# A change to a kernel

A Trainium2 kernel in raw Bass. Each change is traced through the code before it is run; then its result is given, and at the end why.

## The inputs

From the reference program:

~~~python
D_MODEL = 1024
BATCH = 1
SEQ = 256
DEPTH = 1
RNN_WIDTH = 512
RNN_BLOCKS = 8
RNN_BLOCK = RNN_WIDTH // RNN_BLOCKS
RNN_CONV = 4
RG_C = 8.0
NSA_HEADS = 8
NSA_KV_HEADS = 2
HEAD_DIM = 64
NSA_GROUP = NSA_HEADS // NSA_KV_HEADS
NSA_WIDTH = NSA_HEADS * HEAD_DIM
KV_WIDTH = NSA_KV_HEADS * HEAD_DIM
N_NSA_BRANCHES = 3
CMP_LEN = 32
CMP_STRIDE = 16
CMP_HIDDEN = 128
SEL_LEN = 64
SEL_TOPK = 16
WINDOW = 512
Q_BLOCK = 128
SC_WIDTH = 512
SC_CONV = 3
N_MIXERS = 3
N_GROUPS = 4
EXPERTS_PER_GROUP = 8
N_EXPERTS = N_GROUPS * EXPERTS_PER_GROUP
EXPERT_HIDDEN = 256
TOPK_IN_GROUP = 2
IN_SPLITS = (RNN_WIDTH, RNN_WIDTH, NSA_WIDTH) + (KV_WIDTH,) * 6 + (NSA_HEADS * N_NSA_BRANCHES,) + (SC_WIDTH,) * 3 + (N_MIXERS * D_MODEL,)
IN_WIDTH = sum(IN_SPLITS)
RMS_EPS = 1e-6
NEG_INF = -1e30
FORCE_SCORE = 1e6
kernel_name = 'hybrid_rglru_nsa_shortconv_hmoe'
~~~

The reference program's inputs, by name, type and shape:

~~~text
x: float32 [1, 256, 1024]
mix_norm: float32 [1, 1024]
w_in: float32 [1, 1024, 6936]
rnn_conv_w: float32 [1, 4, 512]
rnn_conv_b: float32 [1, 512]
rg_wa: float32 [1, 8, 64, 64]
rg_ba: float32 [1, 8, 64]
rg_wx: float32 [1, 8, 64, 64]
rg_bx: float32 [1, 8, 64]
rg_lambda: float32 [1, 512]
cmp_pe: float32 [1, 2, 32, 64]
cmp_w1: float32 [1, 2, 2048, 128]
cmp_b1: float32 [1, 2, 128]
cmp_w2: float32 [1, 2, 128, 64]
cmp_b2: float32 [1, 2, 64]
q_norm: float32 [1, 64]
k_norm: float32 [1, 3, 64]
sc_conv_w: float32 [1, 3, 512]
w_rnn_out: float32 [1, 512, 1024]
w_nsa_out: float32 [1, 512, 1024]
w_sc_out: float32 [1, 512, 1024]
w_out: float32 [1, 1024, 1024]
ffn_norm: float32 [1, 1024]
router_group_w: float32 [1, 1024, 4]
router_group_b: float32 [1, 4]
router_expert_w: float32 [1, 1024, 32]
router_expert_b: float32 [1, 32]
exp_w_gate: float32 [1, 32, 1024, 256]
exp_w_up: float32 [1, 32, 1024, 256]
exp_w_down: float32 [1, 32, 256, 1024]
~~~

## The kernel

This version passes the check below. Parts that the changes do not touch are left out, as marked.

~~~python
from contextlib import ExitStack
import numpy as np
import concourse.bass as bass
from concourse import mybir
fp32 = mybir.dt.float32
f32r = mybir.dt.float32r
i32 = mybir.dt.int32
ALU = mybir.AluOpType
ACT = mybir.ActivationFunctionType
AX = mybir.AxisListType
P = 128
S, D = 256, 1024
TT = S // P
KD = D // P
W4 = 512
CT = W4 // P
HD = 64
HEADS, GROUPS = 8, 2
HG = HEADS // GROUPS
NCMP, CL, CS = 15, 32, 16
LP = CL // 2
RNN_TAPS, SC_TAPS = 4, 3
NEG = -1e30
EPS = 1e-6
E, EG = 32, 4
NG = E // EG
F = 256
SLOTS = 32
MAXR = S // SLOTS
RING = 3
NLOAD = 6
NDOUBLE = 3
SLOT = 4096
CB = 512
C_RX, C_RY, C_Q, C_KC, C_KSL, C_KWN, C_SB, C_SC, C_SH, C_MG = (
    0, 512, 1024, 1536, 1792, 2048, 2328, 2840, 3352, 3864)
KVA = C_KWN - C_KC
KVB = C_SB - C_KWN
BR = (0, 2, 1)
LOADS = (["q", "kva", "kvb", "rx", "cmp", "ry", "sb", "sc", "sh"]
         + [f"{x}{b}" for b in BR for x in ("ga", "gb", "w")] + ["wo0", "wo1"])
LI = {n: i for i, n in enumerate(LOADS)}
UNITS = [(0, 0), (1, 0), (0, 1), (1, 1)]
def fills_of_unit(u):
    tt = UNITS[u][1]
    return [f"pt{u}_{br}{sb}" for br in range(2) for sb in range(tt + 1)] + [f"ptc{u}", f"o{u}"]
FILLS = ([f"xT{i}" for i in range(4)] + ["q0", "q1", "kva0", "kva1", "kvb0", "kvb1", "kc", "vc", "par", "rx0", "rx1",
# ... lines 48 to 54 left out
FI = {n: i for i, n in enumerate(FILLS)}
SPLIT = ["q", "kva", "kvb", "rx", "ry", "sb", "sc", "sh", "ga0", "gb0", "ga2", "gb2", "ga1", "gb1", "wo0", "wo1"]
SI = {n: 2 * i for i, n in enumerate(SPLIT)}
KH = KD // 2
MADE = {n: (f"{n}0", f"{n}1") for n in SPLIT[:8]}
MADE.update({n: (f"{n}_0", f"{n}_1") for n in SPLIT[8:14]})
MADE.update(wo0=("wo0", "wo1"), wo1=("wo2", "wo3"))
LAST_USE = {"cmp": "hid", **{f"w{b}": f"p{b}_3" for b in BR}}
# ... lines 63 to 67 left out
NROWS = _at
KR = 36
def trunk(nc, x, mix_norm, w_in, rnn_conv_w, rnn_conv_b, rg_wa, rg_ba, rg_wx, rg_bx, rg_lambda,
# ... lines 71 to 75 left out
    with ctx:
        def sb(name, shape, dt=fp32):
            return ctx.enter_context(nc.sbuf_tensor(name, shape, dt))
        def sem(name):
            return ctx.enter_context(nc.semaphore(name))
        ring = sb("ring", [P, RING, SLOT])
        split = ExitStack()
        with split:
            def sb_split(name, shape):
                return split.enter_context(nc.sbuf_tensor(name, shape, f32r))
# ... lines 86 to 105 left out
        b2 = sb("b2", [NCMP, 2, HD])
        rw = sb("rw", [P, KD, KR])
        rb = sb("rb", [P, KR])
        small = sb("small", [P, P])
# ... lines 110 to 114 left out
        def part(area, at, shape):
            n = int(np.prod(shape))
            v = area[:, at:at + n]
            names = "abcd"[:len(shape)]
            return v.rearrange(f"p ({' '.join(names)}) -> p {' '.join(names)}", **dict(zip(names, shape)))
        CTS = CT * S
# ... lines 121 to 158 left out
        x1 = part(a_sc, 0, (TT, D))
        x2T = gate[:].rearrange("p a n -> p (a n)").rearrange("p (k s) -> p k s", k=KD)
        xg = yT[:, 1].rearrange("p c s -> p (c s)").rearrange("p (k s) -> p k s", k=KD)
        o_sb = yT[:, 2].rearrange("p c s -> p (c s)")
        posx = part(a_att, 2 * SLOT, (TT, MAXR * E + EG))
        combx = part(a_att, 2 * SLOT + 640, (TT, MAXR * E + EG))
        hot = part(a_moe, 0, (TT, EG, SLOTS))
        hotw = part(a_moe, 256, (TT, EG, SLOTS))
        hotT = part(a_moe, 512, (TT, P))
        hs = part(a_moe, 768, (F,))
        h = part(a_moe, 1024, (F,))
        hT = part(a_moe, 1280, (2, P))
        lg = part(a_rnn, SLOT, (TT, KR))
        rt = part(a_rnn, SLOT + 80, (12, TT, E))
        rs = part(a_rnn, SLOT + 860, (12, TT))
        psum = ctx.enter_context(nc.psum_tensor("psum", [P, 8, 512], fp32))
        def bank(n):
            return psum[:, FI[n] % 4, :]
        def bank3(n, a, b):
            return bank(n)[:, 0:a * b].rearrange("p (a b) -> p a b", a=a)
        s_ps = [psum[:, b:b + 2, :].rearrange("p a (h s) -> p h a s", h=2) for b in (4, 6)]
        y_ps = psum[:, 0:4, :]
        xo = psum[:, 4:6, :]
        h_ps = psum[:, 6, :]
        t_ps = psum[:, 7, :]
        slot_full = [sem(f"slot_full{i}") for i in range(RING)]
        even_full = [sem(f"even_full{i}") for i in range(NLOAD)]
        odd_full = [sem(f"odd_full{i}") for i in range(NDOUBLE)]
        hi_ready, lo_ready, half_used, xh_ready = map(sem, ("hi_ready", "lo_ready", "half_used", "xh_ready"))
        bank_full = sem("bank_full")
        bank_free = [sem(f"bank_free{i}") for i in range(4)]
        x_loaded = [sem(f"x_loaded{t}") for t in range(TT)]
        gain_loaded, rows_loaded, small_loaded, x_again = map(sem, (
            "gain_loaded", "rows_loaded", "small_loaded", "x_again"))
        ident_ready, consts, pads = sem("ident_ready"), sem("consts"), sem("pads")
        dve_chain, act_chain, pool_chain = sem("dve_chain"), sem("act_chain"), sem("pool_chain")
        x_squares, x_mean, x_root, x_normed = map(sem, ("x_squares", "x_mean", "x_root", "x_normed"))
        qk_mean, qk_root, qk_normed = map(sem, ("qk_mean", "qk_root", "qk_normed"))
        lam_ready, lam_exp, lru_scale = map(sem, ("lam_ready", "lam_exp", "lru_scale"))
        u_ready, r_tanh, th_ready, negth_ready, root_ready = map(sem, (
            "u_ready", "r_tanh", "th_ready", "negth_ready", "root_ready"))
        cx_ready, kc_mean, kc_root, kc_normed = map(sem, ("cx_ready", "kc_mean", "kc_root", "kc_normed"))
        sc_shifted, sc_exped, pc_ready = map(sem, ("sc_shifted", "sc_exped", "pc_ready"))
        scores_full, scores_maxed, scores_exped, probs_ready = map(sem, (
            "scores_full", "scores_maxed", "scores_exped", "probs_ready"))
        y_rnn_ready, y_sc_ready, merged_ready = map(sem, ("y_rnn_ready", "y_sc_ready", "merged_ready"))
        x2_squares, x2_mean, x2_root, x2_normed = map(sem, (
            "x2_squares", "x2_mean", "x2_root", "x2_normed"))
        g_shifted, g_exped, m_shifted, m_exped, picks_ready, rounds_ready = map(sem, (
            "g_shifted", "g_exped", "m_shifted", "m_exped", "picks_ready", "rounds_ready"))
        kpair_done, down_done, gather_done, hotT_done, hT_done, scatter_done = map(sem, (
            "kpair_done", "down_done", "gather_done", "hotT_done", "hT_done", "scatter_done"))
        hot_ready, hotw_ready, silu_done, h_ready, hT_copied, hotT_copied = map(sem, (
            "hot_ready", "hotw_ready", "silu_done", "h_ready", "hT_copied", "hotT_copied"))
        xg_act, xg_dve, o_act, o_dve, y_ready, stored = map(sem, (
            "xg_act", "xg_dve", "o_act", "o_dve", "y_ready", "stored"))
        def copies(name):
            return 2 if name in ("cmp",) else 1
        def slot_count(name):
            i = LI[name]
            return 16 * sum(copies(LOADS[j]) for j in range(i % RING, i + 1, RING))
        def place(j, odd_group):
            return (odd[j][:, :], odd_full[j]) if odd_group and j < NDOUBLE else (even[j], even_full[j])
        def loaded(eng, name):
            eng.wait_ge(slot_full[LI[name] % RING], slot_count(name))
        def slot(name):
            return ring[:, LI[name] % RING, :]
        def full(eng, name):
            eng.wait_ge(bank_full, FI[name] + 1)
        def freed(ins, name):
            ins.then_inc(bank_free[FI[name] % 4], 1)
        def used(eng, name):
            if name in SI:
                eng.wait_ge(lo_ready, SI[name] + 2)
            else:
                full(eng, LAST_USE[name])
        def half_free(eng, n):
            if n >= 2:
                name, hf = SPLIT[(n - 2) // 2], n % 2
                if hf:
                    full(eng, MADE[name][1])
                else:
                    eng.wait_ge(half_used, (n - 2) // 2 + 1)
        def half_of(n):
            name, hf = SPLIT[n // 2], n % 2
            w = KH * {"kvb": KVB}.get(name, CB)
            return slot(name)[:, hf * w:(hf + 1) * w], w
        def bc(ap, shape):
            return ap.to_broadcast(shape)
        block = ctx.enter_context(nc.Block())
        wg_v = exp_w_gate[0].rearrange("(g e) (p k) f -> g p e (k f)", e=EG, p=P)
        wu_v = exp_w_up[0].rearrange("(g e) (p k) f -> g p e (k f)", e=EG, p=P)
        wd_v = exp_w_down[0].rearrange("(g e) (p c) n -> g p e c n", e=EG, p=P)
        win_v = w_in[0].rearrange("(k p) n -> p k n", p=P)
        @block.sync
        def _(sp):
            def columns(name, c0, n):
                dst = slot(name)[:, 0:KD * n].rearrange("p (k n) -> p k n", k=KD)
                sp.dma_start(dst, win_v[:, :, c0:c0 + n]).then_inc(slot_full[LI[name] % RING], 16)
            def whole(name, w):
                dst = slot(name)[:, :].rearrange("p (k n) -> p k n", k=CT)
                sp.dma_start(dst, w[0].rearrange("(k p) n -> p k n", p=P)).then_inc(slot_full[LI[name] % RING], 16)
            def experts(g, j, odd_group=False):
                dst, is_full = place(j, odd_group)
                if j < 4:
                    dst = dst.rearrange("p (m e n) -> p m e n", m=2, e=EG)
                    for m, w in enumerate((wg_v, wu_v)):
                        src = w[g][:, :, j * 2 * F:(j + 1) * 2 * F] if isinstance(g, int) else \
                            w[bass.ds(g, 1), :, :, j * 2 * F:(j + 1) * 2 * F].rearrange("g p e n -> p (g e) n")
                        sp.dma_start(dst[:, m], src).then_inc(is_full, 16)
                else:
                    dst = dst.rearrange("p (e c n) -> p e c n", e=EG, c=2)
                    for c in range(2):
                        lo = (j - 4) * CB
                        src = wd_v[g][:, :, c, lo:lo + CB] if isinstance(g, int) else \
                            wd_v[bass.ds(g, 1), :, :, c, lo:lo + CB].rearrange("g p e n -> p (g e) n")
                        sp.dma_start(dst[:, :, c, :], src).then_inc(is_full, 16)
            for t in range(TT):
                sp.dma_start(tok[:, t, :], x[0, t * P:(t + 1) * P, :]).then_inc(x_loaded[t], 16)
            for i, name in enumerate(LOADS):
                if name == "ga1":
                    full(sp, "p0_3")
                    experts(0, 2)
                elif name == "w1":
                    full(sp, "o3")
                    experts(0, 0)
# ... lines 285 to 287 left out
                if name == "q":
                    columns(name, C_Q, CB)
                elif name == "kva":
                    columns(name, C_KC, KVA)
                elif name == "kvb":
                    columns(name, C_KWN, KVB)
                elif name == "cmp":
                    for kv in range(2):
                        dst = slot(name)[:, kv * LP * P:(kv + 1) * LP * P].rearrange("p (l n) -> p l n", l=LP)
                        sp.dma_start(dst, cmp_w1[0, kv].rearrange("(l p) n -> p l n", p=P)
                                     ).then_inc(slot_full[i % RING], 16)
                elif name in ("rx", "ry", "sb", "sc", "sh"):
                    columns(name, dict(rx=C_RX, ry=C_RY, sb=C_SB, sc=C_SC, sh=C_SH)[name], CB)
                elif name[0] == "g":
                    columns(name, C_MG + int(name[2]) * D + (name[1] == "b") * CB, CB)
                elif name[0:2] == "wo":
                    dst = slot(name)[:, :].rearrange("p (k n) -> p k n", k=KD)
                    sp.dma_start(dst, w_out[0].rearrange("(k p) n -> p k n", p=P)[:, :, int(name[2]) * CB:][:, :, 0:CB]
                                 ).then_inc(slot_full[i % RING], 16)
                else:
                    whole(name, (w_rnn_out, w_nsa_out, w_sc_out)[int(name[1])])
            for j, name in ((3, "w1"), (4, "wo0"), (5, "wo1")):
# ... lines 310 to 312 left out
            for j in range(NDOUBLE):
                experts(1, j, True)
            def reload(g, it, odd_group, js):
                for j in js:
                    if j < NDOUBLE:
                        sp.wait_ge(kpair_done, it * 4 + (j - 7))
                    elif j < 4:
                        sp.wait_ge(kpair_done, it * 4 + (j - 3))
                    else:
                        sp.wait_ge(down_done, it * 2 + (j - 5))
                    experts(g, j, odd_group)
            reload(1, 1, True, range(NDOUBLE, NLOAD))
            with sp.Fori(1, NG // 2) as i:
                for b in range(2):
# ... lines 327 to 335 left out
            for i in range(4):
                sp.wait_ge(y_ready, i + 1)
                t, hf = i // 2, i % 2
                sp.dma_start(out[0, t * P:(t + 1) * P, hf * CB:(hf + 1) * CB], x1[:, t, hf * CB:(hf + 1) * CB]
                             ).then_inc(stored, 16)
            sp.wait_ge(stored, 64)
        @block.gpsimd
        def _(pool):
            g = nc.gpsimd
            n = [0]
            def step(ins):
                n[0] += 1
                ins.then_inc(pool_chain, 1)
            def settle():
                pool.wait_ge(pool_chain, n[0])
# ... lines 351 to 360 left out
            def rows(name, src, c0=0, c1=P):
                r = ROWS[name]
                g.dma_start(prow[r:r + src.shape[0], c0:c1], src).then_inc(rows_loaded, 16)
# ... lines 364 to 382 left out
            step(g.memset(ones[:], 1.0))
            step(g.iota(iot[:], pattern=[[1, SLOTS]], base=0, channel_multiplier=0, allow_small_or_imprecise_dtypes=True))
            step(g.iota(desc[:], pattern=[[-1, E]], base=E, channel_multiplier=0, allow_small_or_imprecise_dtypes=True))
            step(g.iota(thr[:], pattern=[[SLOTS, MAXR]], base=0, channel_multiplier=0, allow_small_or_imprecise_dtypes=True))
            settle()
            g.memset(rxp[:, :, 0:3], 0.0).then_inc(consts, 1)
            step(g.memset(wbd[:], 0.0))
            settle()
            for i, w in enumerate((rg_wa, rg_wx)):
                for hh in range(2):
                    g.dma_start(wbd[hh * HD:(hh + 1) * HD, i, :, hh * HD:(hh + 1) * HD],
                                w[0].rearrange("(c h) i j -> h i c j", h=2)[hh]).then_inc(small_loaded, 16)
            g.dma_start(w2[:], cmp_w2[0].rearrange("v p d -> p v d")).then_inc(small_loaded, 16)
            g.dma_start(b2[:], cmp_b2[0].partition_broadcast(NCMP)).then_inc(small_loaded, 16)
            g.dma_start(rw[:, :, 0:4], router_group_w[0].rearrange("(p k) e -> p k e", p=P)).then_inc(small_loaded, 16)
            g.dma_start(rw[:, :, 4:KR], router_expert_w[0].rearrange("(p k) e -> p k e", p=P)).then_inc(small_loaded, 16)
            g.dma_start(rb[:, 0:4], router_group_b[0].partition_broadcast(P)).then_inc(small_loaded, 16)
            g.dma_start(rb[:, 4:KR], router_expert_b[0].partition_broadcast(P)).then_inc(small_loaded, 16)
            g.memset(zp[:, :, 0:2], 0.0).then_inc(pads, 1)
            g.memset(vbd[:], 0.0).then_inc(pads, 1)
            g.memset(pc[:], 0.0).then_inc(pads, 1)
        N_ROWDMA, N_SMALLDMA = 12, 10
        @block.scalar
        def _(act):
            a = nc.scalar
            act.dma_start(gain[:], mix_norm[0].partition_broadcast(P)).then_inc(gain_loaded, 16)
            done = [0]
            def splits(upto):
                for n in range(done[0], upto):
                    if n % 2 == 0:
                        loaded(act, SPLIT[n // 2])
                    half_free(act, n)
                    src, w = half_of(n)
                    a.copy(wh[:, n % 2, 0:w], src).then_inc(hi_ready, 1)
                done[0] = max(done[0], upto)
            for t in range(TT):
                act.wait_ge(x_loaded[t], 16)
                a.activation(gate[:, 2 * t:2 * t + 2, :].rearrange("p k s -> p (k s)"), tok[:, t, :], ACT.Square,
                             accum_out=small[:, t:t + 1]).then_inc(x_squares, 1)
            act.wait_ge(x_mean, 1)
            a.activation(small[:, 4:6], small[:, 2:4], ACT.Sqrt).then_inc(x_root, 1)
            for i in range(4):
                full(act, f"xT{i}")
                a.copy(xh[:, 4 * (i // 2):4 * (i // 2) + 4, (i % 2) * P:(i % 2 + 1) * P],
                       bank3(f"xT{i}", 4, P)).then_inc(xh_ready, 1)
            splits(3)
            for t in range(TT):
                full(act, f"q{t}")
                freed(a.copy(q_sb[:, t, :], bank(f"q{t}")), f"q{t}")
            splits(5)
            for t in range(TT):
                name = f"kva{t}"
                full(act, name)
                for j in range(2):
                    a.copy(kdup[:, t, :, j, :], bank(name)[:, 0:256].rearrange("p (c d) -> p c d", d=HD))
                freed(a.copy(kvs[:, t, :], bank(name)[:, 256:512]), name)
            splits(7)
            for t in range(TT):
                name = f"kvb{t}"
# ... lines 442 to 444 left out
            splits(8)
            for i, name in enumerate(("kc", "vc")):
                full(act, name)
                freed(a.copy(kcv[:, i], bank3(name, 2, S)), name)
# ... lines 449 to 471 left out
            act.wait_ge(lru_scale, 1)
            for gname, dst, col in (("r", rg, 40), ("i", ig, 44)):
                for i in range(2):
                    name = f"{gname}{i}"
                    full(act, name)
                    for c in range(2):
                        ct = 2 * i + c
                        ins = a.activation(dst[:, ct, :], bank3(name, 2, S)[:, c, :], ACT.Tanh, scale=0.5,
                                           bias=small[:, col + ct:col + ct + 1])
                    freed(ins, name)
            act.wait_ge(bank_free[FI["r1"] % 4], FI["r1"] // 4 + 1)
            splits(13)
            for ct in range(CT):
                ins = a.activation(rg[:, ct, :], rg[:, ct, :], ACT.Tanh, scale=small[:, 48 + ct:49 + ct],
                                   bias=small[:, 48 + ct:49 + ct])
            ins.then_inc(th_ready, 1)
            def exps(n):
                tt = UNITS[n][1]
                w = P * (tt + 1)
                for br in range(2):
                    act.wait_ge(scores_maxed, 2 * n + br + 1)
                    for hh in range(HG):
                        ins = a.activation(s_sb[:, br, hh, 0:w], s_sb[:, br, hh, 0:w], ACT.Exp,
                                           bias=nm[:, br, hh:hh + 1], accum_out=l_sb[:, br, hh:hh + 1])
                    ins.then_inc(scores_exped, 1)
            def turned(n):
                tt = UNITS[n][1]
                for sbk in range(tt + 1):
                    name = f"pt{n}_0{sbk}"
                    full(act, name)
                    freed(a.copy(pT[:, 0, sbk], bank3(name, HG, P)), name)
                full(act, f"ptc{n}")
                freed(a.copy(pTc[:], bank(f"ptc{n}")[:, 0:P]), f"ptc{n}")
            def output(n):
                g, tt = UNITS[n]
                full(act, f"o{n}")
                freed(a.copy(yT[:, 1, 2 * g:2 * g + 2, tt * P:(tt + 1) * P], bank3(f"o{n}", 2, P)), f"o{n}")
            def gates(b, half):
                if b != BR[0]:
                    last = f"p{BR[BR.index(b) - 1]}_{2 * half + 1}"
                    act.wait_ge(bank_free[FI[last] % 4], FI[last] // 4 + 1)
                for t in range(TT):
                    name = f"g{'ab'[half]}{b}_{t}"
                    full(act, name)
                    freed(a.activation(gate[:, 2 * half + t, :], bank(name), ACT.Tanh, scale=0.5), name)
# ... lines 517 to 562 left out
            for i in range(4):
                full(act, f"mT{i}")
                a.mul(xh[:, 4 * (i // 2):4 * (i // 2) + 4, (i % 2) * P:(i % 2 + 1) * P],
                      bank3(f"mT{i}", 4, P), 0.5).then_inc(xh_ready, 1)
            splits(32)
            a.activation(small[:, 92:93], small[:, 4:5], ACT.Sqrt)
# ... lines 569 to 592 left out
                a.copy(hT[:], t_ps[:, 0:2 * P].rearrange("p (c s) -> p c s", c=2)).then_inc(hT_copied, 1)
                act.wait_ge(down_done, it * 2 + 1)
                a.copy(o_sb[:, 0:CB], xo[:, 0, :]).then_inc(o_act, 1)
        @block.vector
        def _(dve):
            v = nc.vector
            n = [0]
            last = [None]
            def do(ins):
                n[0] += 1
                ins.then_inc(dve_chain, 1)
                last[0] = (dve_chain, n[0])
            def signal(ins, s, value):
                ins.then_inc(s, 1)
                last[0] = (s, value)
            def free(ins, name):
                freed(ins, name)
                last[0] = (bank_free[FI[name] % 4], FI[name] // 4 + 1)
            def settle():
                dve.wait_ge(*last[0])
            def chain(ins):
                do(ins)
                settle()
            done = [0]
            def splits(upto):
                for m in range(done[0], upto):
                    dve.wait_ge(hi_ready, m + 1)
                    half_free(dve, m)
                    src, w = half_of(m)
                    signal(v.tensor_tensor(wl[:, m % 2, 0:w], src, wh[:, m % 2, 0:w].bitcast(fp32), ALU.subtract),
                           lo_ready, m + 1)
                done[0] = max(done[0], upto)
            def col(name, i=0, rows=slice(0, P)):
                return pcol[rows, ROWS[name] + i:ROWS[name] + i + 1]
            dve.wait_ge(x_squares, 2)
            signal(v.tensor_scalar(small[:, 2:4], small[:, 0:2], 1.0 / D, EPS, ALU.mult, ALU.add), x_mean, 1)
            settle()
            dve.wait_ge(x_root, 1)
            chain(v.reciprocal(small[:, 6:8], small[:, 4:6]))
            dve.wait_ge(gain_loaded, 16)
            for t in range(TT):
                signal(v.scalar_tensor_tensor(tok[:, t, :], tok[:, t, :], small[:, 6 + t:7 + t], gain[:],
                                              ALU.mult, ALU.mult), x_normed, t + 1)
            for i in range(4):
                dve.wait_ge(xh_ready, i + 1)
                c = slice(4 * (i // 2), 4 * (i // 2) + 4), slice((i % 2) * P, (i % 2 + 1) * P)
                free(v.tensor_tensor(xl[:, c[0], c[1]], bank3(f"xT{i}", 4, P), xh[:, c[0], c[1]].bitcast(fp32),
                                     ALU.subtract), f"xT{i}")
            splits(4)
            def wait_freed(eng, name):
                eng.wait_ge(bank_free[FI[name] % 4], FI[name] // 4 + 1)
            wait_freed(dve, "q1")
            heads = q_sb[:].rearrange("p t (h d) -> p (t h) d", d=HD)
            chain(v.tensor_tensor(sqs[:], q_sb[:], q_sb[:], ALU.mult))
            chain(v.tensor_reduce(ssq[:, :, 0:8], sqs[:].rearrange("p t (h d) -> p t h d", d=HD), AX.X, ALU.add))
            splits(6)
            for i, kk in enumerate((kvs, kvw)):
                wait_freed(dve, ("kva1", "kvb1")[i])
                if i:
                    splits(7)
                chain(v.tensor_tensor(sqs[:, :, 0:P], kk[:, :, 0:P], kk[:, :, 0:P], ALU.mult))
                chain(v.tensor_reduce(ssq[:, :, 8 + 2 * i:10 + 2 * i],
                                      sqs[:, :, 0:P].rearrange("p t (h d) -> p t h d", d=HD), AX.X, ALU.add))
# ... lines 656 to 669 left out
            for kv in range(2):
                for j in range(2):
                    r = slice(j * HD, (j + 1) * HD)
                    for hi in range(2):
                        src = kcv[r, kv].rearrange("p g (m l j) -> p j l g m", m=CS, j=2)[:, j, :, :, hi:hi + NCMP]
                        lo = hi * 8
                        pe = pcol[r, ROWS["pe"] + kv * LP + lo:ROWS["pe"] + kv * LP + lo + 8]
                        ins = v.tensor_tensor(
                            cx[r, kv, lo:lo + 8, :].rearrange("p l (g n) -> p l g n", g=GROUPS), src,
                            bc(pe.unsqueeze(2).unsqueeze(3), [HD, 8, GROUPS, NCMP]), ALU.add)
                        if kv == 1 and j == 1 and hi == 1:
                            signal(ins, cx_ready, 1)
                        else:
                            do(ins)
            splits(9)
# ... lines 685 to 687 left out
            do(v.tensor_tensor(hv, hv, bc(sq12[:, :, 0:HEADS].unsqueeze(3), [P, TT, HEADS, HD]), ALU.mult))
            for br, kk in enumerate((kvs, kvw)):
                for j in range(2):
                    c = HEADS + 2 * br
                    ins = v.tensor_tensor(kd[:, br, :, :, j * HD:(j + 1) * HD],
                                          kk[:, :, 0:P].rearrange("p t (g d) -> p t g d", d=HD),
                                          bc(sq12[:, :, c:c + 2].unsqueeze(3), [P, TT, GROUPS, HD]), ALU.mult)
                    if br == 1 and j == 1:
                        signal(ins, qk_normed, 1)
                    else:
                        do(ins)
            for t in range(TT):
                full(dve, f"qT{t}")
                free(v.tensor_scalar(qT[:, :, t * P:(t + 1) * P], bank3(f"qT{t}", CT, P), small[:, 60:61], None,
                                     ALU.mult), f"qT{t}")
            for i, name in enumerate(("kTs", "kTw")):
                full(dve, name)
                free(v.tensor_scalar(kT[:, i], bank3(name, GROUPS, S), col("kn", 1 + i), None, ALU.mult), name)
            splits(10)
            wait_freed(dve, "rx1")
            for k in range(RNN_TAPS):
                for ct in range(CT):
                    src = rxp[:, ct, k:k + S]
                    wk = col("cw", k * CT + ct)
                    if k == 0:
                        ins = v.tensor_scalar(u[:, ct, :], src, wk, col("cb", ct), ALU.mult, ALU.add)
                    else:
                        ins = v.scalar_tensor_tensor(u[:, ct, :], src, wk, u[:, ct, :], ALU.mult, ALU.add)
# ... lines 716 to 732 left out
            def maxima(n):
                tt = UNITS[n][1]
                w = P * (tt + 1)
                for br in range(2):
                    dve.wait_ge(scores_full, 2 * n + br + 1)
                    if n:
                        full(dve, f"ptc{n - 1}")
                    chain(v.tensor_tensor(s_sb[:, br].rearrange("p (h a) s -> p h a s", a=2)[:, :, :, 0:w],
                                          s_ps[br][:, :, :, 0:w],
                                          bc(cmask[:, 2 * P - w:2 * P].unsqueeze(1).unsqueeze(1), [P, 2, 2, w]), ALU.add))
                    signal(v.tensor_reduce(nm[:, br, :], s_sb[:, br, :, 0:w], AX.X, ALU.max, negate=True),
                           scores_maxed, 2 * n + br + 1)
            def probs(n):
                g, tt = UNITS[n]
                w = P * (tt + 1)
                for br in range(2):
                    dve.wait_ge(scores_exped, 2 * n + br + 1)
                    chain(v.reciprocal(l_sb[:, br, :], l_sb[:, br, :]))
                    gb = ngs[:, tt, :].rearrange("p (h b) -> p h b", b=3)[:, g * HG:(g + 1) * HG, br + 1]
                    chain(v.tensor_tensor(l_sb[:, br, :], l_sb[:, br, :], gb, ALU.mult))
                    signal(v.tensor_tensor(s_sb[:, br, :, 0:w], s_sb[:, br, :, 0:w],
                                           bc(l_sb[:, br, :].unsqueeze(2), [P, HG, w]), ALU.mult),
                           probs_ready, 2 * n + br + 1)
            def turned(n):
                tt = UNITS[n][1]
                for sbk in range(tt + 1):
                    name = f"pt{n}_1{sbk}"
                    full(dve, name)
                    free(v.tensor_copy(pT[:, 1, sbk], bank3(name, HG, P)), name)
# ... lines 762 to 900 left out
            for i in range(4):
                dve.wait_ge(xh_ready, 4 + i + 1)
                c = slice(4 * (i // 2), 4 * (i // 2) + 4), slice((i % 2) * P, (i % 2 + 1) * P)
                free(v.scalar_tensor_tensor(xl[:, c[0], c[1]], bank3(f"mT{i}", 4, P), 0.5,
# ... lines 905 to 931 left out
            def rtv(i, m=E):
                return rt[:, i, :, 0:m]
            def wide(ap, m):
                return bc(ap.unsqueeze(2), [P, TT, m])
            def first(values, top, m, key, dst):
                chain(v.tensor_tensor(rtv(key, m), values, wide(rs[:, top, :], m), ALU.is_equal))
                chain(v.tensor_tensor(rtv(key, m), rtv(key, m), bc(desc[:, 0:m].unsqueeze(1), [P, TT, m]), ALU.mult))
                chain(v.tensor_reduce(rs[:, 11, :], rtv(key, m), AX.X, ALU.max))
                chain(v.tensor_tensor(rtv(dst, m), rtv(key, m), wide(rs[:, 11, :], m), ALU.is_equal))
# ... lines 941 to 949 left out
            def by_group(ap):
                return ap.rearrange("p t (g e) -> p t g e", g=4)
            chain(v.tensor_tensor(by_group(rtv(5)), by_group(el), bc(rtv(3, 4).unsqueeze(3), [P, TT, 4, 8]), ALU.mult))
            chain(v.tensor_tensor(by_group(rtv(5)), by_group(rtv(5)), bc(rtv(4, 4).unsqueeze(3), [P, TT, 4, 8]), ALU.add))
            chain(v.tensor_reduce(rs[:, 5, :], rtv(5), AX.X, ALU.max))
            first(rtv(5), 5, E, 6, 7)
            chain(v.scalar_tensor_tensor(rtv(5), rtv(7), 2 * NEG, rtv(5), ALU.mult, ALU.add))
            chain(v.tensor_reduce(rs[:, 6, :], rtv(5), AX.X, ALU.max))
            signal(v.tensor_tensor(rs[:, 7, :], rs[:, 6, :], rs[:, 5, :], ALU.subtract), m_shifted, 1)
            first(rtv(5), 6, E, 6, 8)
            signal(v.tensor_tensor(rtv(9), rtv(7), rtv(8), ALU.add), picks_ready, 1)
            dve.wait_ge(m_exped, 1)
# ... lines 962 to 985 left out
            def one_hot(c, value):
                signal(v.tensor_tensor(hot[:], bc(iot[:].unsqueeze(1).unsqueeze(1), [P, TT, EG, SLOTS]),
                                       bc(posx[:, :, c].unsqueeze(3), [P, TT, EG, SLOTS]), ALU.is_equal),
                       hot_ready, value)
            def one_hot_weighted(c, value):
                settle()
                signal(v.tensor_tensor(hotw[:], hot[:], bc(combx[:, :, c].unsqueeze(3), [P, TT, EG, SLOTS]), ALU.mult),
                       hotw_ready, value)
            one_hot(slice(0, EG), 1)
            one_hot_weighted(slice(0, EG), 1)
            chain(v.tensor_reduce(small[0:1, 112:113], small[0:1, 104:112], AX.X, ALU.add))
            signal(v.tensor_copy(nrounds[:], small[0:1, 112:113]), rounds_ready, 1)
# ... lines 998 to 1013 left out
            for i in range(4):
                t, hf = i // 2, i % 2
                if i == 0:
                    dve.wait_ge(scatter_done, nr * (2 * NG))
                c = slice(hf * CB, (hf + 1) * CB)
                v.tensor_tensor(x1[:, t, c], y_ps[:, i, :], x1[:, t, c], ALU.add).then_inc(y_ready, 1)
        @block.tensor
        def _(pe):
            t_ = nc.tensor
            def open_(name):
                n = FI[name]
                if n >= 4:
                    pe.wait_ge(bank_free[n % 4], n // 4)
            def close(ins, name):
                ins.then_inc(bank_full, 1)
            def wait_freed(name):
                pe.wait_ge(bank_free[FI[name] % 4], FI[name] // 4 + 1)
            def view(name, k, n):
                return slot(name)[:, 0:k * n].rearrange("p (k n) -> p k n", k=k)
            def by_tokens(name, w, t, c0, n, lhs, k_n=KD):
                dst = bank(name)[:, 0:n]
                for k in range(k_n):
                    ins = t_.matmul(dst, lhs[:, k, t * P:(t + 1) * P], w[:, k, c0:c0 + n], start=k == 0, stop=k == k_n - 1)
                return ins
            def split_block(load, channels=False, turned=None):
                names = MADE[load]
                n = {"kvb": KVB}.get(load, CB)
                for hf in range(2):
                    m = SI[load] + hf
                    if turned:
                        wait_freed(f"{turned}{2 * hf}")
                        wait_freed(f"{turned}{2 * hf + 1}")
                    pe.wait_ge(hi_ready, m + 1)
                    pe.wait_ge(lo_ready, m + 1)
                    whv, wlv = (t[:, m % 2, 0:KH * n].rearrange("p (k n) -> p k n", k=KH) for t in (wh, wl))
                    for i, name in enumerate(names):
                        if hf == 0:
                            open_(name)
                        for c in range(2 if channels else 1):
                            for k in range(KH):
                                kk = hf * KH + k
                                first, final = kk == 0 and c == 0, kk == KD - 1
                                if channels:
                                    dst = bank(name)[:, c * S:(c + 1) * S]
                                    cols = slice((2 * i + c) * P, (2 * i + c + 1) * P)
                                    pairs = ((whv[:, k, cols], xh[:, kk, :]), (whv[:, k, cols], xl[:, kk, :]),
                                             (wlv[:, k, cols], xh[:, kk, :]))
                                else:
                                    dst = bank(name)[:, 0:n]
                                    cols = slice(i * P, (i + 1) * P)
                                    pairs = ((xh[:, kk, cols], whv[:, k, :]), (xh[:, kk, cols], wlv[:, k, :]),
                                             (xl[:, kk, cols], whv[:, k, :]))
                                for q, (lhs, rhs) in enumerate(pairs):
                                    ins = t_.matmul(dst, lhs, rhs, start=first and q == 0, stop=final and q == 2,
                                                    skip_group_check=channels)
                        if hf == 1:
                            close(ins, name)
                    if hf == 0:
                        ins.then_inc(half_used, 1)
            pe.wait_ge(ident_ready, 1)
            def turn_tokens(names, ready=None, by_half=True):
                for i, name in names:
                    t, k0 = (i % 2, 4 * (i // 2)) if by_half else (i // 2, 4 * (i % 2))
                    if ready is not None:
                        ready(i)
                    open_(name)
                    for k in range(4):
                        ins = t_.transpose(bank(name)[:, k * P:(k + 1) * P], tok[:, t, (k0 + k) * P:(k0 + k + 1) * P],
                                           ident[:, :])
                    close(ins, name)
            turn_tokens([(i, f"xT{i}") for i in range(4)], lambda i: pe.wait_ge(x_normed, i % 2 + 1))
            split_block("q", turned="xT")
            split_block("kva")
            split_block("kvb")
            wait_freed("kva1")
            for i, name in enumerate(("kc", "vc")):
                open_(name)
                for g in range(GROUPS):
                    for t in range(TT):
                        ins = t_.transpose(bank(name)[:, g * S + t * P:g * S + (t + 1) * P],
                                           kdup[:, t, i * GROUPS + g].rearrange("p j d -> p (j d)"), ident[:, :])
                close(ins, name)
            pe.wait_ge(consts, 1)
            pe.wait_ge(rows_loaded, 16 * N_ROWDMA)
            open_("par")
            close(t_.transpose(bank("par")[:, 0:P], prow[:, :], ident[:, :]), "par")
            split_block("rx", channels=True)
            pe.wait_ge(qk_normed, 1)
            for t in range(TT):
                open_(f"qT{t}")
                for c in range(CT):
                    ins = t_.transpose(bank(f"qT{t}")[:, c * P:(c + 1) * P], q_sb[:, t, c * P:(c + 1) * P], ident[:, :])
                close(ins, f"qT{t}")
            for br, name in enumerate(("kTs", "kTw")):
                open_(name)
                for g in range(GROUPS):
                    for t in range(TT):
                        ins = t_.transpose(bank(name)[:, g * S + t * P:g * S + (t + 1) * P], kd[:, br, t, g, :],
                                           ident[:, :])
                close(ins, name)
            loaded(pe, "cmp")
            pe.wait_ge(cx_ready, 1)
            open_("hid")
            w1 = slot("cmp")[:, :].rearrange("p (v l n) -> p v l n", v=2, l=LP)
            for kv in range(2):
                for lp in range(LP):
                    ins = t_.matmul(bank("hid")[:, kv * 32:kv * 32 + 30], w1[:, kv, lp, :], cx[:, kv, lp, :],
                                    start=lp == 0, stop=lp == LP - 1)
            close(ins, "hid")
            def scores(n):
                g, tt = UNITS[n]
                w = P * (tt + 1)
                for br in range(2):
                    if n:
                        pe.wait_ge(scores_maxed, 2 * n + br - 1)
                    for hh in range(HG):
                        hd = g * HG + hh
                        r = slice((hd % 2) * HD, (hd % 2 + 1) * HD)
                        ins = t_.matmul(s_ps[br][:, hh // 2, hh % 2, 0:w], qT[r, hd // 2, tt * P:(tt + 1) * P], kT[r, br, g, 0:w],
                                        start=True, stop=True)
                    ins.then_inc(scores_full, 1)
            split_block("ry", channels=True)
            wait_freed("kTw")
            wait_freed("hid")
            scores(0)
            pe.wait_ge(small_loaded, 16 * N_SMALLDMA)
            open_("cmp2")
            for kv in range(2):
                for g in range(GROUPS):
                    c0 = (kv * GROUPS + g) * HD
                    ins = t_.matmul(bank("cmp2")[0:NCMP, c0:c0 + HD], hid[:, kv, g * NCMP:(g + 1) * NCMP], w2[:, kv, :],
                                    start=True, stop=True)
            close(ins, "cmp2")
            pe.wait_ge(u_ready, 1)
            for i, gname in enumerate("ri"):
                for hf in range(2):
                    name = f"{gname}{hf}"
                    open_(name)
                    for c in range(2):
                        ct = 2 * hf + c
                        ins = t_.matmul(bank(name)[:, c * S:(c + 1) * S], wbd[:, i, ct, :], u[:, ct, :],
                                        start=True, stop=True)
                    close(ins, name)
            split_block("sb", channels=True)
            pe.wait_ge(kc_normed, 1)
            open_("kcT")
            for g in range(GROUPS):
                ins = t_.transpose(bank("kcT")[:, g * 16:g * 16 + NCMP], kcd[0:NCMP, g, :], ident[0:NCMP, 0:NCMP])
            close(ins, "kcT")
            split_block("sc", channels=True)
            wait_freed("kcT")
            for a in range(2):
# ... lines 1166 to 1207 left out
            def gates(b, half):
                split_block(f"g{'ab'[half]}{b}")
            def product(b):
                loaded(pe, f"w{b}")
                for i in range(4):
                    half, t = i // 2, i % 2
                    name = f"p{b}_{i}"
                    open_(name)
                    close(by_tokens(name, view(f"w{b}", CT, D), t, half * CB, CB, k_n=CT, lhs=yT[:, b]), name)
# ... lines 1217 to 1246 left out
            def zero(name):
                wait_freed(name)
                t_.matmul(y_ps[:, FI[name] % 4, :], nmask[0:1, 1, 0:1].to_broadcast([1, P]),
                          cmask[0:1, 0:1].to_broadcast([1, CB]), start=True, stop=True)
# ... lines 1251 to 1255 left out
            A = rt[:, 9]
# ... lines 1257 to 1261 left out
            def gather(value):
                pe.wait_ge(hot_ready, value)
                hv = hot[:].rearrange("p t e s -> p t (e s)")
                for b in range(2):
                    for k in range(4):
                        for t in range(TT):
                            ins = t_.matmul(xo[:, b, k * P:(k + 1) * P], tok[:, t, (4 * b + k) * P:(4 * b + k + 1) * P],
                                            hv[:, t, :], start=t == 0, stop=t == TT - 1)
                    ins.then_inc(gather_done, 1)
# ... lines 1271 to 1274 left out
            with pe.Fori(0, nr * (NG // 2)) as i:
                for odd_group in (False, True):
# ... lines 1277 to 1279 left out
                    for j in range(4):
                        w, is_full = place(j, odd_group)
                        pe.wait_ge(is_full, (i if j < NDOUBLE else it) * 32 + 32)
                        w = w.rearrange("p (m e k f) -> p e k m f", m=2, e=EG, k=2)
                        for k in range(2):
# ... lines 1285 to 1302 left out
                    for hf in range(2):
                        pe.wait_ge(even_full[4 + hf], it * 32 + 32)
                        pe.wait_ge((xg_act, xg_dve)[hf], it + 2)
                        w = even[4 + hf].rearrange("p (e c n) -> p e c n", e=EG, c=2)
                        for c in range(2):
# ... lines 1308 to 1312 left out
                    for hf in range(2):
                        pe.wait_ge((o_act, o_dve)[hf], it + 1)
                        for t in range(TT):
                            ins = t_.matmul(y_ps[:, 2 * t + hf, :], hotT[:, t, :], o_sb[:, hf * CB:(hf + 1) * CB],
                                            start=False, stop=False, skip_group_check=True)
                        ins.then_inc(scatter_done, 1)
NAMES = ['x', 'mix_norm', 'w_in', 'rnn_conv_w', 'rnn_conv_b', 'rg_wa', 'rg_ba', 'rg_wx', 'rg_bx', 'rg_lambda',
# ... lines 1320 to 1323 left out
def kernel(**inputs):
# ... lines 1325 to 1328 left out
    for name in NAMES:
        a = np.ascontiguousarray(inputs[name])
        arrays[f"in_{name}"] = a
        args.append(nc.dram_tensor(f"in_{name}", a.shape, mybir.dt.from_np(a.dtype), kind="ExternalInput").ap())
    args.append(nc.dram_tensor("out_0", (1, S, D), fp32, kind="ExternalOutput").ap())
# ... lines 1334 to 1337 left out
~~~

## The check

Each version is built for the chip and then run in the instruction-level simulator with its race detector on. The run must end, and the outputs must be finite and agree with the reference within bounds. A version can fail by a data race, a semaphore race, a deadlock, NaN or inf, wrong values, a read of memory that it has not written, or a refusal by the build. The simulator fills memory that was never written with NaN and refuses most reads of bytes that still belong to an earlier tile.

## Change 1, to the kernel above

~~~diff
--- before.py
+++ after.py
@@ -184,7 +184,8 @@
         slot_full = [sem(f"slot_full{i}") for i in range(RING)]
         even_full = [sem(f"even_full{i}") for i in range(NLOAD)]
         odd_full = [sem(f"odd_full{i}") for i in range(NDOUBLE)]
-        hi_ready, lo_ready, half_used, xh_ready = map(sem, ("hi_ready", "lo_ready", "half_used", "xh_ready"))
+        hi_ready, lo_ready, hi_used, lo_used, xh_ready = map(sem, (
+            "hi_ready", "lo_ready", "hi_used", "lo_used", "xh_ready"))
         bank_full = sem("bank_full")
         bank_free = [sem(f"bank_free{i}") for i in range(4)]
         x_loaded = [sem(f"x_loaded{t}") for t in range(TT)]
@@ -232,13 +233,16 @@
                 eng.wait_ge(lo_ready, SI[name] + 2)
             else:
                 full(eng, LAST_USE[name])
-        def half_free(eng, n):
+        def high_free(eng, n):
+            if n >= 2:
+                eng.wait_ge(hi_used, n - 1)
+        def low_free(eng, n):
             if n >= 2:
                 name, hf = SPLIT[(n - 2) // 2], n % 2
                 if hf:
                     full(eng, MADE[name][1])
                 else:
-                    eng.wait_ge(half_used, (n - 2) // 2 + 1)
+                    eng.wait_ge(lo_used, (n - 2) // 2 + 1)
         def half_of(n):
             name, hf = SPLIT[n // 2], n % 2
             w = KH * {"kvb": KVB}.get(name, CB)
@@ -411,7 +415,7 @@
                 for n in range(done[0], upto):
                     if n % 2 == 0:
                         loaded(act, SPLIT[n // 2])
-                    half_free(act, n)
+                    high_free(act, n)
                     src, w = half_of(n)
                     a.copy(wh[:, n % 2, 0:w], src).then_inc(hi_ready, 1)
                 done[0] = max(done[0], upto)
@@ -617,7 +621,7 @@
             def splits(upto):
                 for m in range(done[0], upto):
                     dve.wait_ge(hi_ready, m + 1)
-                    half_free(dve, m)
+                    low_free(dve, m)
                     src, w = half_of(m)
                     signal(v.tensor_tensor(wl[:, m % 2, 0:w], src, wh[:, m % 2, 0:w].bitcast(fp32), ALU.subtract),
                            lo_ready, m + 1)
@@ -1043,33 +1047,32 @@
                     if turned:
                         wait_freed(f"{turned}{2 * hf}")
                         wait_freed(f"{turned}{2 * hf + 1}")
-                    pe.wait_ge(hi_ready, m + 1)
-                    pe.wait_ge(lo_ready, m + 1)
-                    whv, wlv = (t[:, m % 2, 0:KH * n].rearrange("p (k n) -> p k n", k=KH) for t in (wh, wl))
-                    for i, name in enumerate(names):
-                        if hf == 0:
-                            open_(name)
-                        for c in range(2 if channels else 1):
-                            for k in range(KH):
-                                kk = hf * KH + k
-                                first, final = kk == 0 and c == 0, kk == KD - 1
-                                if channels:
-                                    dst = bank(name)[:, c * S:(c + 1) * S]
-                                    cols = slice((2 * i + c) * P, (2 * i + c + 1) * P)
-                                    pairs = ((whv[:, k, cols], xh[:, kk, :]), (whv[:, k, cols], xl[:, kk, :]),
-                                             (wlv[:, k, cols], xh[:, kk, :]))
-                                else:
-                                    dst = bank(name)[:, 0:n]
-                                    cols = slice(i * P, (i + 1) * P)
-                                    pairs = ((xh[:, kk, cols], whv[:, k, :]), (xh[:, kk, cols], wlv[:, k, :]),
-                                             (xl[:, kk, cols], whv[:, k, :]))
-                                for q, (lhs, rhs) in enumerate(pairs):
-                                    ins = t_.matmul(dst, lhs, rhs, start=first and q == 0, stop=final and q == 2,
-                                                    skip_group_check=channels)
-                        if hf == 1:
-                            close(ins, name)
-                    if hf == 0:
-                        ins.then_inc(half_used, 1)
+                    for low in range(2):
+                        pe.wait_ge((hi_ready, lo_ready)[low], m + 1)
+                        wv = (wh, wl)[low][:, m % 2, 0:KH * n].rearrange("p (k n) -> p k n", k=KH)
+                        for i, name in enumerate(names):
+                            if hf == 0 and not low:
+                                open_(name)
+                            for c in range(2 if channels else 1):
+                                for k in range(KH):
+                                    kk = hf * KH + k
+                                    for xp in ((xh,) if low else (xh, xl)):
+                                        start = kk == 0 and c == 0 and xp is xh and not low
+                                        stop = kk == KD - 1 and low == 1
+                                        if channels:
+                                            ct = 2 * i + c
+                                            ins = t_.matmul(bank(name)[:, c * S:(c + 1) * S],
+                                                            wv[:, k, ct * P:(ct + 1) * P], xp[:, kk, :],
+                                                            start=start, stop=stop, skip_group_check=True)
+                                        else:
+                                            ins = t_.matmul(bank(name)[:, 0:n], xp[:, kk, i * P:(i + 1) * P],
+                                                            wv[:, k, :], start=start, stop=stop)
+                            if hf == 1 and low:
+                                close(ins, name)
+                        if not low:
+                            ins.then_inc(hi_used, 1)
+                        elif hf == 0:
+                            ins.then_inc(lo_used, 1)
             pe.wait_ge(ident_ready, 1)
             def turn_tokens(names, ready=None, by_half=True):
                 for i, name in names:
~~~

### Trace

1. The diff by hunk.
   - Semaphores: `half_used` goes; `hi_used` and `lo_used` arrive.
   - `half_free` becomes `high_free` (waits `hi_used` at n-1) and `low_free` (the old rule, with `lo_used` for `half_used`).
   - ScalarE `splits`: the wait before `a.copy(wh[:, n % 2, 0:w], src)` becomes `high_free`.
   - VectorE `splits`: the wait before the subtract into `wl[:, m % 2]` becomes `low_free`.
   - TensorE `split_block`: each half becomes a high pass (reads `wh`, `xh`, `xl`) and a low pass (reads `wl`, `xh`). `open_` falls in the first high pass, `close` in the second low pass, `hi_used` after every high pass, `lo_used` after the low pass of half 0.

2. Counts of `hi_used`. Half m raises it once, so it reaches m+1 after half m's high pass. `high_free(n)` waits for n-1, that is half n-2, the previous occupant of the same `n % 2` slot. Trips: n=0 and 1 wait for nothing; n=2 needs 1 (half 0); n=3 needs 2 (half 1); n=16 needs 15 (half 14); n=31 needs 30 (half 29). The increment sits on the last matmul of the pass, and the Trainium skill's TensorE page says matmuls start and complete in program order, so TensorE's reads of `wh` are finished. TensorE's side of the reuse is closed by `ins.then_inc(hi_used, 1)`.

3. Counts of `lo_used`. Raised once per block, after half 0's low pass. `low_free(2)` needs 1, `low_free(4)` needs 2, `low_free(30)` needs 15; the k-th block gives k. Odd m waits for `full(eng, MADE[name][1])`, and that close now follows the last low matmul of half 1, so m=3 waits for `q1`. Every reader of `wl` is in the low pass, so its reuse closes.

4. Accumulation in PSUM. Does the split disturb the groups? For a token block such as `q`, bank `q0` gets start at kk=0, `xp is xh`, high pass, half 0; stop at kk=7 with `low == 1`, a single matmul. In between come 8 hi×xh, 8 hi×xl and 8 lo×xh products, the same 24 as before. For `channels`, start comes only at c=0, kk=0; the columns of c=1 find their bits cleared by that start and overwrite first, as the PSUM rules allow for disjoint columns of one bank. `q0` and `q1` are consecutive fills, so they are open in different banks. Values agree apart from summation order.

5. Order of `bank_full`. `full` waits for `FI[name] + 1`, so closes must run in fill order. In half 1, low pass, `close(ins, name)` runs for names[0] and then names[1], after each name's own low matmuls. The order is unchanged.

6. Could the new waits form a cycle? TensorE half 0 needs `hi_ready` 1, then `lo_ready` 1. VectorE's subtract 0 needs only `hi_ready` 1. Half 1 needs 2 and 2; n=0 and n=1 on ScalarE wait for no use. ScalarE's n=2 in `splits(3)` needs `hi_used` 1, which half 0 gives without any later ScalarE step. Then `full(act, "q0")` needs half 1's low pass, which needs subtract 1, inside `splits(4)` and unblocked. VectorE's subtract 2 needs `hi_ready` 3 and `lo_used` 1, both given. Compared with the old order, ScalarE's wait is met earlier and VectorE's at the corresponding place, so no cycle appears.

7. Who else reads `wh`? The VectorE subtract does: `v.tensor_tensor(wl[:, m % 2, 0:w], src, wh[:, m % 2, 0:w].bitcast(fp32), ALU.subtract)`, signalling `lo_ready` at m+1. ScalarE overwrites `wh[:, n % 2]` at n = m+2. Does anything order subtract m before copy m+2? Formerly `half_used` came after TensorE had waited `lo_ready` at m+1, so the old wait carried VectorE's read along. Now `hi_used` for half m follows `pe.wait_ge((hi_ready, lo_ready)[low], m + 1)` with low=0, which is `hi_ready` alone.

8. First trip, m=0 and n=2. ScalarE runs copies 0 and 1, then for n=2: `loaded(act, "kva")`, `high_free(act, 2)` = `hi_used >= 1`, then the copy into `wh[:, 0]`.
   - TensorE before `hi_used` 1: `wait_freed("xT0")`, `wait_freed("xT1")`, `hi_ready >= 1`, sixteen high matmuls. The xT frees come from VectorE's `xl` subtracts, which stand before `splits(4)` in VectorE's program; they say nothing of subtract 0.
   - VectorE: after the four `xl` steps, `hi_ready >= 1`, then subtract 0 reads `wh[:, 0]`.
   - Does `kva`'s load carry the order? It is the second entry of LOADS in ring slot 1 of 3, the first user of that slot, so it need not wait for `lo_ready`. Its printed arm `columns(name, C_KC, KVA)` has no such wait; the omitted lines ahead of it in the load loop stand where ring reuse would be guarded, which this load has no need of.
   - ScalarE's earlier waits are `x_loaded`, `x_mean`, `full` of xT0 to xT3 and `hi_ready`-free copies; none follows subtract 0.
   
   So the read of `wh[:, 0]` by VectorE and its rewrite by ScalarE have no path between them.

9. Does timing or another wait save it elsewhere? For n=3, ScalarE has already passed `full(act, "q1")`, which follows the low pass of half 1 and thus `lo_ready` 2, so that pair is ordered. For n=4, in the same `splits(5)`, only `hi_used >= 3` stands against subtract 2, which lies in `splits(4)` on VectorE with `lo_used` to wait for; again unordered. The long run of `splits(32)` after the mT copies may meet the same gap in consecutive copies. In the likely schedule subtract 0 may finish before sixteen 512-column matmuls do, but that is duration, not a semaphore.

10. The remaining places. The source in the ring is still guarded: `used` waits for `lo_ready` at `SI[name] + 2`, after both the copy and the subtract of the half. `hi_ready` and `lo_ready` have one incrementing engine each, as do `hi_used` and `lo_used`, so no wait can be met by a foreign increment. Operands are the same kinds as before, with one extra semaphore.

11. Weighing. Arithmetic, bank order and progress hold. The fault is the dropped transitive edge: `hi_used` certifies TensorE's reads of `wh` but not VectorE's. It exists on every schedule as a missing order and is met at the third copy, before any value could differ at an output. The expected result is a race report on `wh` between ScalarE's write and VectorE's read.

Verdict before the run: it fails with a data race (chance of passing: 5 in 100).

### Result

The version failed with a data race.

~~~text
RaceCondition: Single-core race (core 0)
WRITE(wh) without proper synchronization with prior op READ(wh) which is DVE instruction #9, but this WRITE is only synchronized with DVE instructions through #6.
Prior Instruction I-775 : DVE TensorTensor wait:S[hi_ready]>=1 out=[dt.float32r@wl_set:[[4096, 128], [1, 2048]]] in=[dt.float32@ring_set:[[12288, 128], [1, 2048]], dt.float32@wh_set:[[4096, 128], [1, 2048]]] op=AluOpType.subtract  update:S[lo_ready]++1
Current Instruction I-443 : ACT TensorCopy wait:S[hi_used]>=1 out=[dt.float32r@wh_set:[[4096, 128], [1, 2048]]] in=[dt.float32@ring_set+4096:[[12288, 128], [1, 2048]]]  update:S[hi_ready]++1
~~~

## Trying a fix

Steps 7 and 8 found this: DVE #9, subtract 0 (`hi_ready` >= 1), reads `wh` slot 0; ACT copy 2 (`hi_used` >= 1) rewrites it, ordered only through DVE #6. `high_free` must also await subtract n-2, `lo_ready` n-1; `low_free` needs nothing, since only TensorE reads `wl`.

~~~diff
--- before.py
+++ after.py
@@ -237,4 +237,5 @@
             if n >= 2:
                 eng.wait_ge(hi_used, n - 1)
+                eng.wait_ge(lo_ready, n - 1)
         def low_free(eng, n):
             if n >= 2:
~~~

Subtract m raises `lo_ready` to m+1, so copy n, with m = n-2, waits for n-1: copy 2 for 1, copy 31 for 30. The kernel's old wait implied the same count through TensorE, so no new cycle should arise, and the low pass still need not finish first. VectorE alone raises `lo_ready`. The remaining risk is a second fault that the early stop hid, such as left-out code relying on the former wait; it looks small. Chance of passing: 92 in 100.

The patched version passed the check.

The pass confirms that the added wait removes the race and that the split passes end with right values in the simulator; the patched version was not run on a chip. The patch cures the fault. It gives up only the overlap of a `wh` copy with the subtract still reading that slot. The copy may still overlap the low pass. No other place to mend shows in the printed code.

## Why change 1 failed

A buffer may be rewritten only after every reader has finished. Before the change, `half_used` or the block's last close followed TensorE's wait for `lo_ready`, which covered VectorE's read of `wh`. The rule comes from the code and the message. The Trainium skill's architecture page calls unsynchronised access by parallel engines a real hazard; a chip could compute the `wl` of half m from the `wh` of half m+2. How often it would was not measured.

The trace in hindsight. The trace's forecast of a race was right, by the cause the message names. Steps 7 and 8 decided it, and step 8's doubt about left-out load lines is settled by the result. Step 8's list of ScalarE's earlier waits leaves out `loaded` for `q`, which does not follow subtract 0 either. Step 9's pair of copy 4 with subtract 2 follows from the printed code, if the left-out load lines add no wait for `kvb`, though no run names it. Its remark on `splits(32)` leans on left-out ScalarE lines, and its "long run" is wrong: the merged tokens behind `mT` need every gate, whose halves end at 27, so at most four copies are left there. Only copies 30 and 31 stand in that run; they come after `full` of the `mT` fills, and so after the merged tokens and subtracts 28 and 29, which VectorE makes ahead of its last merges: they do not meet the gap there. The patched version runs the same split passes, which bears out steps 4 to 6 in the simulator.

To carry over. When a buffer-reuse semaphore is split or moved earlier, list every reader of the buffer and check which of them the old signal covered only through its producer's other waits.
